# A change to a kernel

A Trainium2 kernel in Tile. Each change is traced through the code before it is run; then its result is given, and at the end why.

## The inputs

From the reference program:

~~~python
D_MODEL = 1024
BATCH = 1
SEQ = 256
DEPTH = 1
DEC_BATCH = 1
DEC_SEQ = 1024
PAST_LEN = 256
GRID_W = 64
N_HEADS = 8
N_KV_HEADS = 2
HEAD_DIM = 64
GROUP = N_HEADS // N_KV_HEADS
ATTN_W = N_HEADS * HEAD_DIM
KV_W = N_KV_HEADS * HEAD_DIM
WINDOW = 128
ATTN_SCALE = HEAD_DIM ** -0.5
ROPE_BASE = 10000.0
ROPE_PAIRS_AXIS = HEAD_DIM // 4
D_RNN = 512
N_RNN_BLOCKS = 8
RNN_BLOCK = D_RNN // N_RNN_BLOCKS
CONV_W = 4
CONV_LEFT = 2
RG_C = 8.0
D_MIX = ATTN_W + D_RNN
D_IN = ATTN_W + 2 * KV_W + 2 * D_RNN
N_MOD = 6
PEER_HEADS = 8
N_KEYS = 128
N_EXPERTS = N_KEYS * N_KEYS
PEER_DQ = 256
PEER_TOPK = 16
PEER_BLOCK = 128
EPS = 1e-6
kernel_name = "hymba_rglru_swa_peer_diffusion_step"
_drawn_inputs = setup_inputs
def setup_inputs(seed: int = 0) -> dict:
    key = jax.random.key(seed)
    ks = jax.random.split(key, 32)
    f32 = jnp.float32
    nrm = lambda k, shape, s: jax.random.normal(k, shape, f32) * s
    a0 = jax.random.uniform(ks[13], (DEPTH, 2, D_RNN), f32, 0.9, 0.999)
    sig = a0 ** (1.0 / RG_C)
    rg_lambda = jnp.log(sig) - jnp.log1p(-sig)
    return {
        "x_prompt": nrm(ks[0], (BATCH, SEQ, D_MODEL), 1.0),
        "x_sample": nrm(ks[1], (DEC_BATCH, DEC_SEQ, D_MODEL), 1.0),
        "cache_k": nrm(ks[2], (DEC_BATCH, DEPTH, PAST_LEN, N_KV_HEADS, HEAD_DIM), 1.0),
        "cache_v": nrm(ks[3], (DEC_BATCH, DEPTH, PAST_LEN, N_KV_HEADS, HEAD_DIM), 1.0),
        "state_rnn": nrm(ks[4], (DEC_BATCH, DEPTH, 2, D_RNN), 0.5),
        "c": nrm(ks[5], (DEC_BATCH, D_MODEL), 1.0),
        "c_ctx": nrm(ks[6], (D_MODEL,), 1.0),
        "w_mod": nrm(ks[7], (DEPTH, D_MODEL, N_MOD * D_MODEL), 0.5 * D_MODEL ** -0.5),
        "b_mod": nrm(ks[8], (DEPTH, N_MOD * D_MODEL), 0.02),
        "g_norm_mix": 1.0 + nrm(ks[9], (DEPTH, D_MODEL), 0.1),
        "g_norm_ffn": 1.0 + nrm(ks[10], (DEPTH, D_MODEL), 0.1),
        "w_in": nrm(ks[11], (DEPTH, D_MODEL, D_IN), D_MODEL ** -0.5),
        "conv_w": nrm(ks[12], (DEPTH, CONV_W, D_RNN), CONV_W ** -0.5),
        "conv_b": nrm(ks[14], (DEPTH, D_RNN), 0.02),
        "rg_w_a": nrm(ks[15], (DEPTH, 2, N_RNN_BLOCKS, RNN_BLOCK, RNN_BLOCK), RNN_BLOCK ** -0.5),
        "rg_b_a": nrm(ks[16], (DEPTH, 2, D_RNN), 0.02),
        "rg_w_i": nrm(ks[17], (DEPTH, 2, N_RNN_BLOCKS, RNN_BLOCK, RNN_BLOCK), RNN_BLOCK ** -0.5),
        "rg_b_i": nrm(ks[18], (DEPTH, 2, D_RNN), 0.02),
        "rg_lambda": rg_lambda,
        "attn_sink": nrm(ks[19], (DEPTH, N_HEADS), 0.5),
        "w_out": nrm(ks[20], (DEPTH, D_MIX, D_MODEL), D_MIX ** -0.5),
        "peer_w_query": nrm(ks[21], (DEPTH, D_MODEL, PEER_HEADS, PEER_DQ), D_MODEL ** -0.5),
        "peer_sub_keys": nrm(ks[22], (DEPTH, PEER_HEADS, 2, N_KEYS, PEER_DQ // 2), (PEER_DQ // 2) ** -0.5),
        "peer_u": nrm(ks[23], (DEPTH, N_EXPERTS, D_MODEL), D_MODEL ** -0.5),
        "peer_v": nrm(ks[24], (DEPTH, N_EXPERTS, D_MODEL), PEER_HEADS ** -0.5),
        "g_final": 1.0 + nrm(ks[25], (D_MODEL,), 0.1),
    }
def setup_inputs(seed=0):
    import zlib
    import numpy as np
    out = dict(_drawn_inputs(seed))
    spreads = {}
    factors = {'cache_k': 5.086,
     'cache_v': 4.367,
     'g_norm_ffn': 3.041,
     'rg_b_a': 8.0,
     'rg_b_i': 7.58,
     'attn_sink': 35.495}
    for name, (base, spread) in spreads.items():
        noise = np.random.default_rng([zlib.crc32(name.encode()), seed]).standard_normal(out[name].shape)
        drawn = base * np.exp(spread * noise) if base else spread * noise
        out[name] = __import__('jax').numpy.asarray(drawn.astype(out[name].dtype))
    for name, factor in factors.items():
        out[name] = (out[name] * factor).astype(out[name].dtype)
    return out
~~~

## The kernel

This version passes the check below.

~~~python
from contextlib import ExitStack
import numpy as np
import concourse.bass as bass
import concourse.tile as tile
from concourse import mybir
from concourse._compat import with_exitstack
F32 = mybir.dt.float32
F32R = mybir.dt.float32r
F16 = mybir.dt.float16
BF16 = mybir.dt.bfloat16
I32 = mybir.dt.int32
U32 = mybir.dt.uint32
AF = mybir.ActivationFunctionType
OP = mybir.AluOpType
AX = mybir.AxisListType
PSUM = bass.MemoryType.PSUM
DRAM = bass.MemoryType.DRAM
P = 128
D = 1024
KD = D // P
S_CTX = 256
S_LAT = 1024
N_CTX = S_CTX // P
N_LAT = S_LAT // P
NT = N_CTX + N_LAT
NH = 8
HD = 64
GRID_W = 64
NEXP = 16384
EPS = 1e-6
BIG = 3.0e38
MASKED = -1.0e30
SCALE = HD ** -0.5
SEGS = [(0, 1, 16), (1, 1, 8), (2, 1, 5), (3, 1, 4), (4, 1, 3), (5, 3, 2), (8, 8, 1)]
NC = sum(n * b for _, n, b in SEGS)
CSTEP = 32768.0
N_DENSE = 0
N_GATHER = N_LAT - N_DENSE
TD = N_DENSE * P
@with_exitstack
def body(ctx: ExitStack, tc: tile.TileContext, i, o):
    nc = tc.nc
    V, A, T, G = nc.vector, nc.scalar, nc.tensor, nc.gpsimd
    def pool(es, name, bufs=1, **kw):
        return es.enter_context(tc.tile_pool(name=name, bufs=bufs, reuse_waits="tile", **kw))
    const = pool(ctx, "const", side="right")
    keep = pool(ctx, "keep", side="right")
    dram = pool(ctx, "dram", space=DRAM)
    def load(name, shape, p=const, dt=F32):
        t = p.tile(shape, dt, name=name)
        nc.sync.dma_start(t, i[name])
        return t
    ident = load("ident", [P, P])
    cvec = load("cvec", [P, KD, 2])
    gmix = load("gmix", [P, KD])
    chan = load("chan", [P, 4, 15])
    sink = load("sink", [P, NH])
    ctab = load("ctab", [P, NC])
    nhalf = const.tile([P, 1], F32, name="nhalf")
    V.memset(nhalf, -0.5)
    nsink = const.tile([P, NH], F32, name="nsink")
    V.tensor_scalar(nsink, sink, -1.0, None, op0=OP.mult)
    x1d = [dram.tile([P, D], F32, name=f"x1d{t}") for t in range(NT)]
    h2d = [dram.tile([P, D], F32, name=f"h2d{t}") for t in range(NT)]
    modd = dram.tile([2, 4 * D], F32, name="modd")
    a1 = const.tile([P, KD, 2], F32, name="a1")
    b1 = const.tile([P, KD, 2], F32, name="b1")
    lru = const.tile([P, 4, 8], F32, name="lru")
    def split(hi, lo, src, eng=None):
        A.activation(hi, src, AF.Copy)
        (eng or V).tensor_tensor(lo, src, hi, op=OP.subtract)
    def mm3(out, lhs, rhs, first, last):
        T.matmul(out, lhs[0], rhs[0], start=first, stop=False)
        T.matmul(out, lhs[0], rhs[1], start=False, stop=False)
        T.matmul(out, lhs[1], rhs[0], start=False, stop=last)
    def rstd_of(ss, p):
        m = p.tile([P, 1], F32, name="rs_m", bufs=3)
        V.tensor_scalar(m, ss, 1.0 / D, EPS, op0=OP.mult, op1=OP.add)
        r = p.tile([P, 1], F32, name="rs_r", bufs=3)
        G.tensor_tensor(r, m, nhalf, op=OP.pow)
        s = p.tile([P, 1], F32, name="rs_s", bufs=3)
        V.tensor_scalar(s, r, r, m, op0=OP.mult, op1=OP.mult)
        V.tensor_scalar(s, s, -0.5, 1.5, op0=OP.mult, op1=OP.add)
        V.tensor_tensor(r, r, s, op=OP.mult)
        return r
    def modulations():
        with ExitStack() as es:
            p1 = pool(es, "mod")
            ps = pool(es, "modp", 2, space=PSUM)
            bmod = load("bmod", [2, 6 * D], p1)
            gffn = load("gffn", [2, D], p1)
            sig = p1.tile([P, KD, 2], F32, name="sig")
            A.activation(sig, cvec, AF.Tanh, scale=0.5)
            V.tensor_scalar(sig, sig, 0.5, 0.5, op0=OP.mult, op1=OP.add)
            V.tensor_tensor(sig, cvec, sig, op=OP.mult)
            modr = p1.tile([2, 6 * D], F32, name="modr")
            for n in range(12):
                w = p1.tile([P, KD, 512], F32, name="w", bufs=4)
                for k in range(0, KD, 4):
                    nc.sync.dma_start(w[:, k:k + 4], i["w_mod"][n, :, k:k + 4])
                p = ps.tile([2, 512], F32, name="p")
                for k in range(KD):
                    T.matmul(p, sig[:, k, :], w[:, k, :], start=(k == 0), stop=(k == KD - 1))
                V.tensor_tensor(modr[:, n * 512:(n + 1) * 512], p, bmod[:, n * 512:(n + 1) * 512], op=OP.add)
                if n == 3:
                    pc = ps.tile([P, 2 * KD, 2], F32, name="pc", bufs=1)
                    for v in range(2 * KD):
                        T.transpose(pc[:, v, :], modr[:, v * P:(v + 1) * P], ident[:2, :2])
                    V.tensor_copy(b1, pc[:, 0:KD])
                    V.tensor_scalar(a1, pc[:, KD:2 * KD], 1.0, None, op0=OP.add)
                    V.tensor_tensor(a1, a1, gmix[:, :, None].to_broadcast([P, KD, 2]), op=OP.mult)
            V.scalar_tensor_tensor(modr[:, 4 * D:5 * D], modr[:, 4 * D:5 * D], 1.0, gffn, op0=OP.add, op1=OP.mult)
            nc.sync.dma_start(modd, modr[:, 2 * D:6 * D])
    def mod_row(t, cond, v):
        nc.sync.dma_start(t, modd[cond:cond + 1, v * D:(v + 1) * D].to_broadcast([P, D]))
        return t
    def lru_constants():
        with ExitStack() as es:
            lt = pool(es, "lt")
            lam = chan[:, :, 9:11]
            z, q, r, acc = (lt.tile([P, 4, 2], F32, name=f"l{n}") for n in range(4))
            V.tensor_scalar(q, lam, -1.0, None, op0=OP.mult)
            V.tensor_tensor(z, lam, q, op=OP.min)
            A.activation(z, z, AF.Exp)
            V.tensor_scalar(r, z, 2.0, None, op0=OP.add)
            V.reciprocal(r, r)
            V.tensor_tensor(z, z, r, op=OP.mult)
            V.tensor_tensor(r, z, z, op=OP.mult)
            V.tensor_scalar(acc, r, 1.0 / 17, 1.0 / 15, op0=OP.mult, op1=OP.add)
            for n in (13, 11, 9, 7, 5, 3, 1):
                V.tensor_tensor(acc, acc, r, op=OP.mult)
                V.tensor_scalar(acc, acc, 1.0 / n, None, op0=OP.add)
            V.tensor_tensor(acc, acc, z, op=OP.mult)
            V.tensor_scalar(q, q, 0.0, None, op0=OP.max)
            V.scalar_tensor_tensor(acc, acc, 2.0, q, op0=OP.mult, op1=OP.add)
            V.tensor_scalar(lru[:, :, 0:2], acc, -4.0, None, op0=OP.mult)
            V.tensor_scalar(lru[:, :, 2:4], acc, 4.0, None, op0=OP.mult)
            V.tensor_scalar(lru[:, :, 4:8], chan[:, :, 5:9], 0.5, None, op0=OP.mult)
    def front(cond):
        lat = cond == 1
        S, n, x_in, pre = ((S_CTX, N_CTX, i["x_prompt"], "c"), (S_LAT, N_LAT, i["x_sample"], "l"))[cond]
        t_0 = N_CTX if lat else 0
        NB = min(512, S)
        with ExitStack() as fs:
            fo = pool(fs, pre + "fo")
            qT = fo.tile([P, 4, S], F32, name="qT")
            gy = fo.tile([P, 4, S], F32, name="gy")
            with ExitStack() as es:
                fi = pool(es, pre + "fi")
                kT = fi.tile([P, S], F32, name="kT")
                vv = fi.tile([P, n, P], F32, name="vv")
                xr = fi.tile([P, 4, S + 3], F32, name="xr")
                project(cond, pre, S, n, x_in, NB, qT, gy, kT, vv, xr)
                if lat:
                    rotate(pre, qT, kT)
                with ExitStack() as e2:
                    lr = pool(e2, pre + "lr")
                    at = pool(e2, pre + "at")
                    ps = pool(e2, pre + "ps", space=PSUM)
                    recur(cond, lr, ps, S, NB, gy, xr)
                    attend(cond, at, ps, S, n, qT, kT, vv)
            finish(cond, pre, S, n, t_0, x_in, qT, gy)
    def project(cond, pre, S, n, x_in, NB, qT, gy, kT, vv, xr):
        lat = cond == 1
        with ExitStack() as es:
            hp = pool(es, pre + "hp")
            ps = pool(es, pre + "pp", 2, space=PSUM)
            hh = hp.tile([P, KD, S], F32R, name="hh")
            hl = hp.tile([P, KD, S], F32R, name="hl")
            for t in range(n):
                ts = slice(t * P, (t + 1) * P)
                x = hp.tile([P, D], F32, name="x", bufs=2)
                nc.sync.dma_start(x, x_in[ts, :])
                f = hp.tile([P, KD, P], F32, name="f", bufs=2)
                ss = hp.tile([P, 1], F32, name="ss", bufs=2)
                A.activation(f.rearrange("p k t -> p (k t)"), x, AF.Square, accum_out=ss)
                rs = rstd_of(ss, hp)
                V.tensor_scalar(x, x, rs, None, op0=OP.mult)
                for kk in range(2):
                    p = ps.tile([P, 4, P], F32, name="tr")
                    for k in range(4):
                        T.transpose(p[:, k, :], x[:, (kk * 4 + k) * P:(kk * 4 + k + 1) * P], ident)
                    for k in range(4):
                        kc = kk * 4 + k
                        A.activation(f[:, kc, :], p[:, k, :], AF.Identity,
                                     scale=a1[:, kc, cond:cond + 1], bias=b1[:, kc, cond:cond + 1])
                split(hh[:, :, ts], hl[:, :, ts], f)
            V.memset(xr[:, :, 0:2], 0.0)
            V.memset(xr[:, :, S + 2:S + 3], 0.0)
            for m in (6, 7, 8, 9, 10, 11, 12, 13, 4, 5, 0, 1, 2, 3):
                w = hp.tile([P, KD, P], F32, name="w", bufs=2)
                nc.sync.dma_start(w, i["w_in"][m])
                wh = hp.tile([P, KD, P], F32R, name="wh", bufs=2)
                wl = hp.tile([P, KD, P], F32R, name="wl", bufs=2)
                split(wh, wl, w)
                for b in range(S // NB):
                    bs = slice(b * NB, (b + 1) * NB)
                    p = ps.tile([P, NB], F32, name="mm", bufs=3)
                    for k in range(KD):
                        mm3(p, (wh[:, k], wl[:, k]), (hh[:, k, bs], hl[:, k, bs]), k == 0, k == KD - 1)
                    if m < 4:
                        A.activation(qT[:, m, bs], p, AF.Copy)
                    elif m == 4:
                        A.activation(kT[:, bs], p, AF.Copy)
                    elif m == 5:
                        vT = hp.tile([P, NB], F32, name="vT", bufs=1)
                        A.activation(vT, p, AF.Copy)
                        pt = ps.tile([P, NB // P, P], F32, name="tr")
                        for t in range(NB // P):
                            T.transpose(pt[:, t, :], vT[:, t * P:(t + 1) * P], ident)
                        V.tensor_copy(vv[:, b * NB // P:(b + 1) * NB // P, :], pt)
                    elif m < 10:
                        A.activation(xr[:, m - 6, 2 + b * NB:2 + (b + 1) * NB], p, AF.Copy)
                    else:
                        A.activation(gy[:, m - 10, bs], p, AF.Gelu_apprx_tanh)
            if not lat:
                pt = ps.tile([P, n, P], F32, name="tr")
                for t in range(n):
                    T.transpose(pt[:, t, :], kT[:, t * P:(t + 1) * P], ident)
                kk = hp.tile([P, n, P], F32, name="kk")
                V.tensor_copy(kk, pt)
                nc.sync.dma_start(o["new_k"].rearrange("(t p) c -> p t c", p=P), kk)
                nc.sync.dma_start(o["new_v"].rearrange("(t p) c -> p t c", p=P), vv)
    def rotate(pre, qT, kT):
        with ExitStack() as es:
            hp = pool(es, pre + "ro")
            ps = pool(es, pre + "rp", 2, space=PSUM)
            cosT = load("cosT", [P, S_LAT], hp)
            sinT = load("sinT", [P, S_LAT], hp)
            swap = load("swap", [P, P], hp)
            for m in (4, 0, 1, 2, 3):
                for b in range(2):
                    bs = slice(b * 512, (b + 1) * 512)
                    src = kT[:, bs] if m == 4 else qT[:, m, bs]
                    p = ps.tile([P, 512], F32, name="mm")
                    T.matmul(p, swap, src, start=True, stop=True)
                    t1 = hp.tile([P, 512], F32, name="t1", bufs=2)
                    V.tensor_tensor(t1, p, sinT[:, bs], op=OP.mult)
                    G.tensor_tensor(src, src, cosT[:, bs], op=OP.mult)
                    V.tensor_tensor(src, src, t1, op=OP.add)
    def recur(cond, st, ps, S, NB, gy, xr):
        lat = cond == 1
        fin = st.tile([P, 4, 2], F32, name="fin")
        for c in range(4):
            xc = st.tile([P, S], F32, name="xc", bufs=2)
            V.tensor_scalar(xc, xr[:, c, 0:S], chan[:, c, 0:1], chan[:, c, 4:5], op0=OP.mult, op1=OP.add)
            for j in range(1, 4):
                V.scalar_tensor_tensor(xc, xr[:, c, j:j + S], chan[:, c, j:j + 1], xc, op0=OP.mult, op1=OP.add)
            hs = []
            for d in range(2):
                wg = st.tile([P, 2, P], F32, name="wg", bufs=2)
                nc.sync.dma_start(wg, i["w_rg"][d, c])
                av = st.tile([P, S], F32, name="av", bufs=2)
                gi = st.tile([P, S], F32, name="gi", bufs=2)
                bv = st.tile([P, S], F32, name=f"bv{d}")
                for b in range(S // NB):
                    bs = slice(b * NB, (b + 1) * NB)
                    for g, dst in ((0, av), (1, gi)):
                        p = ps.tile([P, NB], F32, name="gate", bufs=1)
                        T.matmul(p, wg[:, g, :], xc[:, bs], start=True, stop=True)
                        A.activation(dst[:, bs], p, AF.Tanh, scale=0.5, bias=lru[:, c, 4 + 2 * g + d:5 + 2 * g + d])
                nl = lru[:, c, d:d + 1]
                pl = lru[:, c, 2 + d:3 + d]
                A.activation(bv, av, AF.Tanh, scale=pl, bias=pl)
                A.activation(av, av, AF.Exp, scale=nl, bias=nl)
                tv = st.tile([P, S], F32, name="tv")
                V.tensor_scalar(tv, bv, 2.0, 2.0, op0=OP.mult, op1=OP.add)
                V.reciprocal(tv, tv)
                V.tensor_tensor(bv, bv, tv, op=OP.mult)
                A.activation(bv, bv, AF.Sqrt)
                V.scalar_tensor_tensor(gi, gi, 1.0, xc, op0=OP.add, op1=OP.mult)
                V.tensor_tensor(gi, bv, gi, op=OP.mult)
                init = chan[:, c, 11 + d:12 + d] if lat else 0.0
                if d == 0:
                    V.tensor_tensor_scan(bv, av, gi, init, op0=OP.mult, op1=OP.add)
                else:
                    V.tensor_tensor_scan(bv[:, ::-1], av[:, ::-1], gi[:, ::-1], init, op0=OP.mult, op1=OP.add)
                hs.append(bv)
            if not lat:
                V.tensor_copy(fin[:, c, 0:1], hs[0][:, S - 1:S])
                V.tensor_copy(fin[:, c, 1:2], hs[1][:, 0:1])
            V.tensor_tensor(hs[0], hs[0], hs[1], op=OP.add)
            V.tensor_tensor(gy[:, c, :], hs[0], gy[:, c, :], op=OP.mult)
        if not lat:
            nc.sync.dma_start(o["new_rnn"], fin)
    def attend(cond, st, ps, S, n, qT, kT, vv):
        lat = cond == 1
        base = S_CTX if lat else 0
        if lat:
            kc = load("kcT", [P, S_CTX], st)
            vc = load("vc", [P, 2, P], st)
            maskf = load("maskf", [P, 2, P], st)
            identb = st.tile([P, P], BF16, name="identb")
            V.tensor_copy(identb, ident)
            maskb = st.tile([P, 2, P], BF16, name="maskb")
            V.tensor_copy(maskb, maskf)
        for t in range(n):
            ts = slice(t * P, (t + 1) * P)
            lo, hi = (max(t - 1, 0), min(t + 1, n - 1)) if lat else (0, n - 1)
            W = (hi - lo + 1) * P + base
            H2 = W // 2
            nk = W // P
            for g in range(2):
                gs = slice(g * 64, g * 64 + 64)
                pr = st.tile([P, 4, W], F32, name="pr", bufs=2)
                negm = st.tile([P, 4], F32, name="negm", bufs=2)
                sums = st.tile([P, 4], F32, name="sums", bufs=2)
                den = st.tile([P, 4], F32, name="den", bufs=2)
                for c in range(4):
                    h = g * 4 + c
                    s = ps.tile([P, 2, 512], F32, name="s", bufs=2)
                    qh = qT[gs, c, ts]
                    for bank in range(2):
                        c0, c1 = bank * H2, (bank + 1) * H2
                        mms = []
                        if c0 < base:
                            e = min(c1, base)
                            mms.append((0, e - c0, qh, kc[gs, c0:e]))
                        if c1 > base:
                            b0 = max(c0, base)
                            k0 = lo * P - base
                            mms.append((b0 - c0, H2, qh, kT[gs, k0 + b0:k0 + c1]))
                        if lat:
                            for blk, mi in ((t - 1, 0), (t + 1, 1)):
                                if lo <= blk <= hi:
                                    m0 = base + (blk - lo) * P
                                    b0, e = max(m0, c0), min(m0 + P, c1)
                                    if b0 < e:
                                        mms.append((b0 - c0, e - c0, identb, maskb[:, mi, b0 - m0:e - m0]))
                        for x, (u0, u1, lhs, rhs) in enumerate(mms):
                            T.matmul(s[:, bank, u0:u1], lhs, rhs, start=(x == 0), stop=(x == len(mms) - 1),
                                     skip_group_check=True)
                    V.reduce_max(den[:, c:c + 1], s[:, :, :H2], axis=AX.XY)
                    V.tensor_scalar(negm[:, c:c + 1], den[:, c:c + 1], -SCALE, nsink[:, h:h + 1], op0=OP.mult, op1=OP.min)
                    A.activation(pr[:, c].rearrange("p (b w) -> p b w", b=2), s[:, :, :H2], AF.Exp,
                                 bias=negm[:, c:c + 1], scale=SCALE, accum_out=sums[:, c:c + 1])
                V.tensor_tensor(den, sink[:, g * 4:g * 4 + 4], negm, op=OP.add)
                A.activation(den, den, AF.Exp)
                V.tensor_tensor(den, den, sums, op=OP.add)
                V.reciprocal(den, den)
                for c in range(4):
                    G.tensor_scalar(pr[:, c], pr[:, c], den[:, c:c + 1], None, op0=OP.mult)
                po = ps.tile([P, 4, P], F32, name="po", bufs=1)
                for j in range(nk):
                    pt = ps.tile([P, 4, P], F32, name="pt", bufs=2)
                    for c in range(4):
                        T.transpose(pt[:, c], pr[:, c, j * P:(j + 1) * P], ident)
                    pT = st.tile([P, 4, P], F32, name="pT", bufs=3)
                    A.activation(pT, pt, AF.Copy)
                    if lat and j < 2:
                        vb = vc[:, j, gs]
                    else:
                        vb = vv[:, lo + j - (2 if lat else 0), gs]
                    T.matmul(po[gs], vb, pT, start=(j == 0), stop=(j == nk - 1))
                A.activation(qT[gs, :, ts], po[gs], AF.Copy)
    def finish(cond, pre, S, n, t_0, x_in, qT, gy):
        with ExitStack() as es:
            wp = pool(es, pre + "wo")
            ps = pool(es, pre + "po", 2, space=PSUM)
            ga1, sh2, a2 = (mod_row(wp.tile([P, D], F32, name=f"mod{v}"), cond, v) for v in range(3))
            woh, wol = [], []
            for k in range(KD):
                w = wp.tile([P, D], F32, name="w", bufs=2)
                nc.sync.dma_start(w, i["w_out"][k])
                wh = wp.tile([P, D], F32R, name=f"wh{k}")
                wl = wp.tile([P, D], F32R, name=f"wl{k}")
                split(wh, wl, w)
                woh.append(wh)
                wol.append(wl)
            for t in range(n):
                ts = slice(t * P, (t + 1) * P)
                oh = wp.tile([P, KD, P], F32R, name="oh", bufs=2)
                ol = wp.tile([P, KD, P], F32R, name="ol", bufs=2)
                split(oh[:, 0:4], ol[:, 0:4], qT[:, :, ts])
                split(oh[:, 4:8], ol[:, 4:8], gy[:, :, ts])
                x = wp.tile([P, D], F32, name="x", bufs=2)
                nc.sync.dma_start(x, x_in[ts, :])
                h2 = wp.tile([P, D], F32, name="h2", bufs=2)
                for hf in range(2):
                    cols = slice(hf * 512, (hf + 1) * 512)
                    p = ps.tile([P, 512], F32, name="mm", bufs=3)
                    for k in range(KD):
                        mm3(p, (oh[:, k], ol[:, k]), (woh[k][:, cols], wol[k][:, cols]), k == 0, k == KD - 1)
                    V.tensor_tensor(h2[:, cols], p, ga1[:, cols], op=OP.mult)
                    V.tensor_tensor(x[:, cols], h2[:, cols], x[:, cols], op=OP.add)
                nc.sync.dma_start(x1d[t_0 + t], x)
                ss = wp.tile([P, 1], F32, name="ss", bufs=2)
                A.activation(h2, x, AF.Square, accum_out=ss)
                rs = rstd_of(ss, wp)
                V.scalar_tensor_tensor(h2, x, rs, a2, op0=OP.mult, op1=OP.mult)
                V.tensor_tensor(h2, h2, sh2, op=OP.add)
                nc.sync.dma_start(h2d[t_0 + t], h2)
    def transpose_h2(st, ps, hh, hl, tiles):
        for n, t in enumerate(tiles):
            ts = slice(n * P, (n + 1) * P)
            h2 = st.tile([P, D], F32, name="h2", bufs=2)
            nc.sync.dma_start(h2, h2d[t])
            for kk in range(2):
                p = ps.tile([P, 4, P], F32, name="tr", bufs=2)
                for k in range(4):
                    T.transpose(p[:, k], h2[:, (kk * 4 + k) * P:(kk * 4 + k + 1) * P], ident)
                split(hh[:, kk * 4:kk * 4 + 4, ts], hl[:, kk * 4:kk * 4 + 4, ts], p)
    def retrieve(pre, tiles, sink_of):
        n = len(tiles)
        N = n * P
        nb = -(-N // 512)
        NB = N // nb
        with ExitStack() as es:
            st = pool(es, pre + "r")
            ps = pool(es, pre + "rp", 2, space=PSUM)
            hh = st.tile([P, KD, N], F32R, name="hh")
            hl = st.tile([P, KD, N], F32R, name="hl")
            transpose_h2(st, ps, hh, hl, tiles)
            keys = load("keysT", [P, 16, P], st)
            qs = st.tile([P, 16, N], F32, name="qs")
            for m in range(16):
                w = st.tile([P, KD, P], F32, name="w", bufs=2)
                nc.sync.dma_start(w, i["w_query"][m])
                wh = st.tile([P, KD, P], F32R, name="wh", bufs=2)
                wl = st.tile([P, KD, P], F32R, name="wl", bufs=2)
                split(wh, wl, w)
                for b in range(nb):
                    bs = slice(b * NB, (b + 1) * NB)
                    p = ps.tile([P, NB], F32, name="mm")
                    for k in range(KD):
                        mm3(p, (wh[:, k], wl[:, k]), (hh[:, k, bs], hl[:, k, bs]), k == 0, k == KD - 1)
                    A.activation(qs[:, m, bs], p, AF.Copy)
            for x, t in enumerate(tiles):
                vals = st.tile([P, 16, 16], F32, name="vals", bufs=2)
                idxs = st.tile([P, 16, 16], U32, name="idxs", bufs=2)
                for qd in range(4):
                    s = ps.tile([P, 4, P], F32, name="sc", bufs=3)
                    for j in range(4):
                        T.matmul(s[:, j], qs[:, qd * 4 + j, x * P:(x + 1) * P], keys[:, qd * 4 + j], start=True, stop=True)
                    for j in range(4):
                        v, ix = vals[:, qd * 4 + j], idxs[:, qd * 4 + j]
                        V.max(v[:, 0:8], s[:, j])
                        V.max_index(ix[:, 0:8], v[:, 0:8], s[:, j])
                        rest = st.tile([P, P], F32, name="rest", bufs=2)
                        V.match_replace(out=rest, in_to_replace=v[:, 0:8], in_values=s[:, j], imm_value=-BIG)
                        V.max(v[:, 8:16], rest)
                        V.max_index(ix[:, 8:16], v[:, 8:16], rest)
                sink_of(t, *combine(st, vals, idxs))
    def combine(st, vals, idxs):
        v1, v2 = (vals.rearrange("p (h s) k -> p h s k", s=2)[:, :, s, :] for s in range(2))
        idf = st.tile([P, 16, 16], F32, name="idf")
        V.tensor_copy(idf, idxs)
        i1, i2 = (idf.rearrange("p (h s) k -> p h s k", s=2)[:, :, s, :] for s in range(2))
        V.tensor_scalar(i1, i1, 128.0, 1.0, op0=OP.mult, op1=OP.add)
        cand = st.tile([P, NH, NC], F32, name="cand")
        key = st.tile([P, NH, NC], F32, name="key")
        off = 0
        for a0, na, nb in SEGS:
            for dst, x, y in ((cand, v1, v2), (key, i1, i2)):
                V.tensor_tensor(dst[:, :, off:off + na * nb].rearrange("p h (a b) -> p h a b", b=nb),
                                x[:, :, a0:a0 + na, None].to_broadcast([P, NH, na, nb]),
                                y[:, :, None, 0:nb].to_broadcast([P, NH, na, nb]), op=OP.add)
            off += na * nb
        left = st.tile([P, NH, NC], F32, name="left")
        top = st.tile([P, NH, 16], F32, name="top")
        for h in range(NH):
            V.max(top[:, h, 0:8], cand[:, h, :])
            V.match_replace(out=left[:, h, :], in_to_replace=top[:, h, 0:8], in_values=cand[:, h, :], imm_value=-BIG)
            V.max(top[:, h, 8:16], left[:, h, :])
            V.match_replace(out=left[:, h, :], in_to_replace=top[:, h, 8:16], in_values=left[:, h, :], imm_value=-BIG)
        nm = st.tile([P, NH, 16], F32, name="nm")
        V.tensor_tensor(nm, top, top[:, :, 0:1].to_broadcast([P, NH, 16]), op=OP.subtract)
        A.activation(nm, nm, AF.Exp)
        z = st.tile([P, NH], F32, name="z")
        V.reduce_sum(z, nm, axis=AX.X)
        V.reciprocal(z, z)
        V.tensor_tensor(cand, cand, top[:, :, 0:1].to_broadcast([P, NH, NC]), op=OP.subtract)
        A.activation(cand, cand, AF.Exp)
        V.tensor_tensor(cand, cand, z[:, :, None].to_broadcast([P, NH, NC]), op=OP.mult)
        flat = lambda x: x.rearrange("p h c -> p (h c)")
        ctb = ctab[:, None, :].to_broadcast([P, NH, NC])
        parts = [key]
        for n in range(2):
            bits = st.tile([P, NH, NC], I32, name="bits")
            if n == 0:
                V.tensor_scalar(bits, cand.bitcast(I32), 15, None, op0=OP.logical_shift_right)
            else:
                V.tensor_scalar(bits, cand.bitcast(I32), 32767, None, op0=OP.bitwise_and)
            pf = st.tile([P, NH, NC], F32, name=f"pf{n}")
            V.tensor_copy(pf, bits)
            V.tensor_scalar(pf, pf, 1.0, None, op0=OP.add)
            parts.append(pf)
        got = []
        for n, part in enumerate(parts):
            V.tensor_tensor(part, part, ctb, op=OP.add)
            V.scalar_tensor_tensor(flat(part), flat(left), -0.5 * BIG, flat(part), op0=OP.is_le, op1=OP.mult)
            srt = st.tile([P, NH, 16], F32, name="srt")
            for h in range(NH):
                V.max(srt[:, h, 0:8], part[:, h, :])
                rest = st.tile([P, NC], F32, name="rest2", bufs=2)
                V.match_replace(out=rest, in_to_replace=srt[:, h, 0:8], in_values=part[:, h, :], imm_value=0.0)
                V.max(srt[:, h, 8:16], rest)
            w = st.tile([P, NH, 16], I32, name=f"wi{n}")
            V.tensor_scalar(srt, srt, -1.0, None, op0=OP.add)
            V.tensor_copy(w, srt)
            V.tensor_scalar(w, w, NEXP - 1 if n == 0 else 32767, None, op0=OP.bitwise_and)
            got.append(w.rearrange("p h k -> p (h k)"))
        return got
    def weight_of(gw, hi, lo):
        V.tensor_scalar(hi, hi, 15, None, op0=OP.logical_shift_left)
        V.tensor_tensor(gw.bitcast(I32), hi, lo, op=OP.bitwise_or)
    picks = {}
    def to_gather(t, eid, hi, lo):
        e = keep.tile([P, P], I32, name=f"eid{t}")
        V.tensor_copy(e, eid)
        gw = keep.tile([P, P], F32, name=f"gw{t}")
        weight_of(gw, hi, lo)
        picks[t] = (e, gw)
    gat = pool(ctx, "gat", side="right")
    NROW = 6
    KB = 16
    def row():
        return gat.tile([P, D], F32, name="row", bufs=NROW)
    def final(t, cond, y):
        ga2 = mod_row(row(), cond, 3)
        x1 = row()
        nc.sync.dma_start(x1, x1d[t])
        V.tensor_tensor(y, y, ga2, op=OP.mult)
        V.tensor_tensor(x1, y, x1, op=OP.add)
        ss = gat.tile([P, 1], F32, name="ss", bufs=2)
        A.activation(ga2, x1, AF.Square, accum_out=ss)
        rs = rstd_of(ss, gat)
        gfin = row()
        nc.sync.dma_start(gfin, i["gfin"][None, :].to_broadcast([P, D]))
        V.scalar_tensor_tensor(x1, x1, rs, gfin, op0=OP.mult, op1=OP.mult)
        if cond:
            nc.sync.dma_start(o["y_sample"][(t - N_CTX) * P:(t - N_CTX + 1) * P, :], x1)
        else:
            nc.sync.dma_start(o["y_prompt"][t * P:(t + 1) * P, :], x1)
    def mix(t):
        eid, gw = picks[t]
        h2 = gat.tile([P, D], F32, name="h2")
        nc.sync.dma_start(h2, h2d[t])
        acc = gat.tile([P, D], F32, name="acc")
        for b in range(P // KB):
            act = gat.tile([P, KB], F32, name="act", bufs=2)
            for j in range(KB):
                k = b * KB + j
                u = row()
                G.indirect_dma_start(out=u, out_offset=None, in_=i["peer_u"],
                                     in_offset=bass.IndirectOffsetOnAxis(ap=eid[:, k:k + 1], axis=0))
                V.scalar_tensor_tensor(u, u, 1.0, h2, op0=OP.mult, op1=OP.mult, accum_out=act[:, j:j + 1])
            w = gat.tile([P, KB], F32, name="w", bufs=2)
            A.activation(w, act, AF.Gelu_apprx_tanh)
            V.tensor_tensor(w, w, gw[:, b * KB:(b + 1) * KB], op=OP.mult)
            for j in range(KB):
                k = b * KB + j
                v = row()
                G.indirect_dma_start(out=v, out_offset=None, in_=i["peer_v"],
                                     in_offset=bass.IndirectOffsetOnAxis(ap=eid[:, k:k + 1], axis=0))
                if k == 0:
                    V.tensor_scalar(acc, v, w[:, j:j + 1], None, op0=OP.mult)
                else:
                    V.scalar_tensor_tensor(acc, v, w[:, j:j + 1], acc, op0=OP.mult, op1=OP.add)
        final(t, int(t >= N_CTX), acc)
    modulations()
    lru_constants()
    front(0)
    retrieve("c", range(N_CTX), to_gather)
    front(1)
    for t in range(N_CTX):
        mix(t)
    retrieve("g", range(N_CTX, N_CTX + 4), to_gather)
    retrieve("h", range(N_CTX + 4, N_CTX + 8), to_gather)
    for t in range(N_CTX, NT):
        mix(t)
def rope_tables():
    rows = S_LAT // GRID_W
    row = np.repeat(np.arange(rows, dtype=np.float32), GRID_W)
    col = np.tile(np.arange(GRID_W, dtype=np.float32), rows)
    na = HD // 4
    inv = np.power(np.float32(10000.0), -np.arange(na, dtype=np.float32) / np.float32(na)).astype(np.float32)
    ang = np.concatenate([row[:, None] * inv, col[:, None] * inv], axis=-1).astype(np.float32)
    cos, sin = np.cos(ang).T, np.sin(ang).T
    return (np.concatenate([cos] * 4).astype(np.float32),
            np.concatenate([-sin, sin, -sin, sin]).astype(np.float32))
def layout(x):
    f = np.float32
    c = np.ascontiguousarray
    a = {}
    a["ident"] = np.eye(P, dtype=f)
    sw = np.zeros((P, P), f)
    for m in range(P):
        sw[m ^ 32, m] = 1.0
    a["swap"] = sw
    q, k = np.arange(P)[:, None], np.arange(P)[None, :]
    a["maskf"] = c(np.stack([np.where(k >= q, 0.0, MASKED), np.where(k <= q, 0.0, MASKED)], 1).astype(f))
    a["ctab"] = c(np.broadcast_to(np.arange(NC, dtype=f) * f(CSTEP), (P, NC)))
    a["cosT"], a["sinT"] = (c(t) for t in rope_tables())
    cond = np.stack([x["c_ctx"], x["c"][0]], -1)
    a["cvec"] = c(cond.reshape(KD, P, 2).transpose(1, 0, 2))
    a["bmod"] = c(np.broadcast_to(x["b_mod"][0], (2, 6 * D)))
    a["gmix"] = c(x["g_norm_mix"][0].reshape(KD, P).T)
    a["gffn"] = c(np.broadcast_to(x["g_norm_ffn"][0], (2, D)))
    a["gfin"] = c(x["g_final"])
    rows = [x["conv_w"][0], x["conv_b"][0][None], x["rg_b_a"][0], x["rg_b_i"][0], x["rg_lambda"][0],
            x["state_rnn"][0, 0], np.zeros((2, 512), f)]
    a["chan"] = c(np.concatenate(rows).reshape(15, 4, P).transpose(2, 1, 0))
    a["sink"] = c(np.broadcast_to(x["attn_sink"][0], (P, NH)))
    a["w_mod"] = c(x["w_mod"][0].reshape(KD, P, 12, 512).transpose(2, 1, 0, 3))
    heads = [h for m in range(4) for h in (m, m + 4)]
    w_in = x["w_in"][0]
    wq = w_in[:, :512].reshape(D, NH, HD)[:, heads].reshape(D, 512)
    w_in = np.concatenate([wq, w_in[:, 512:]], 1)
    a["w_in"] = c(w_in.reshape(KD, P, 14, P).transpose(2, 1, 0, 3))
    w_out = x["w_out"][0]
    wo = np.concatenate([w_out[:512].reshape(NH, HD, D)[heads].reshape(512, D), w_out[512:]])
    a["w_out"] = c(wo.reshape(KD, P, D))
    rg = np.zeros((2, 4, P, 2, P), f)
    for g, name in enumerate(("rg_w_a", "rg_w_i")):
        w = x[name][0].reshape(2, 4, 2, 64, 64)
        rg[:, :, :64, g, :64] = w[:, :, 0]
        rg[:, :, 64:, g, 64:] = w[:, :, 1]
    a["w_rg"] = rg
    a["w_query"] = c(x["peer_w_query"][0].reshape(KD, P, 16, P).transpose(2, 1, 0, 3))
    a["keysT"] = c(x["peer_sub_keys"][0].reshape(16, P, P).transpose(2, 0, 1))
    a["kcT"] = c(x["cache_k"][0, 0].reshape(S_CTX, P).T)
    a["vc"] = c(x["cache_v"][0, 0].reshape(2, P, P).transpose(1, 0, 2))
    a["x_prompt"] = c(x["x_prompt"][0])
    a["x_sample"] = c(x["x_sample"][0])
    a["peer_u"] = c(x["peer_u"][0])
    a["peer_v"] = c(x["peer_v"][0])
    return a
OUTS = {"y_prompt": (S_CTX, D), "y_sample": (S_LAT, D), "new_k": (S_CTX, P), "new_v": (S_CTX, P), "new_rnn": (P, 4, 2)}
def kernel(**inputs):
    import concourse.bacc as bacc
    from concourse.bass_utils import run_bass_kernel_spmd
    nc = bacc.Bacc("TRN2", target_bir_lowering=False, num_devices=1)
    arrays = layout({k: np.asarray(v) for k, v in inputs.items()})
    i = {n: nc.dram_tensor(f"in_{n}", a.shape, mybir.dt.from_np(a.dtype), kind="ExternalInput").ap()
         for n, a in arrays.items()}
    o = {n: nc.dram_tensor(f"out_{n}", s, F32, kind="ExternalOutput").ap() for n, s in OUTS.items()}
    with tile.TileContext(nc) as tc:
        body(tc, i, o)
    r = run_bass_kernel_spmd(nc, [{f"in_{n}": a for n, a in arrays.items()}], core_ids=[0])
    g = {n: r.results[0][f"out_{n}"] for n in OUTS}
    return (g["y_prompt"].reshape(1, S_CTX, D), g["y_sample"].reshape(1, S_LAT, D),
            g["new_k"].reshape(1, 1, S_CTX, 2, HD), g["new_v"].reshape(1, 1, S_CTX, 2, HD),
            g["new_rnn"].transpose(2, 1, 0).reshape(1, 1, 2, 512))
~~~

## The check

Each version is built for the chip and then run in the instruction-level simulator with its race detector on. The run must end, and the outputs must be finite and agree with the reference within bounds. A version can fail by a data race, a semaphore race, a deadlock, NaN or inf, wrong values, a read of memory that it has not written, or a refusal by the build. The simulator fills memory that was never written with NaN and refuses most reads of bytes that still belong to an earlier tile. Tile gives a tile its slot at its first write; tiles of one tag take their slots in the order in which the code first writes them, while other ready work may be reordered; a deadlock over slots is found when the kernel is built.

## Change 1, to the kernel above

~~~diff
--- before.py
+++ after.py
@@ -34,9 +34,12 @@
 SEGS = [(0, 1, 16), (1, 1, 8), (2, 1, 5), (3, 1, 4), (4, 1, 3), (5, 3, 2), (8, 8, 1)]
 NC = sum(n * b for _, n, b in SEGS)
 CSTEP = 32768.0
-N_DENSE = 0
+N_DENSE = 5
 N_GATHER = N_LAT - N_DENSE
 TD = N_DENSE * P
+N_RES = 2
+GROUP = 4
+G_SCALE = 32768.0
 @with_exitstack
 def body(ctx: ExitStack, tc: tile.TileContext, i, o):
     nc = tc.nc
@@ -400,7 +403,7 @@
                 for k in range(4):
                     T.transpose(p[:, k], h2[:, (kk * 4 + k) * P:(kk * 4 + k + 1) * P], ident)
                 split(hh[:, kk * 4:kk * 4 + 4, ts], hl[:, kk * 4:kk * 4 + 4, ts], p)
-    def retrieve(pre, tiles, sink_of):
+    def retrieve(pre, tiles, consumer):
         n = len(tiles)
         N = n * P
         nb = -(-N // 512)
@@ -408,28 +411,31 @@
         with ExitStack() as es:
             st = pool(es, pre + "r")
             ps = pool(es, pre + "rp", 2, space=PSUM)
-            hh = st.tile([P, KD, N], F32R, name="hh")
-            hl = st.tile([P, KD, N], F32R, name="hl")
-            transpose_h2(st, ps, hh, hl, tiles)
             keys = load("keysT", [P, 16, P], st)
             qs = st.tile([P, 16, N], F32, name="qs")
-            for m in range(16):
-                w = st.tile([P, KD, P], F32, name="w", bufs=2)
-                nc.sync.dma_start(w, i["w_query"][m])
-                wh = st.tile([P, KD, P], F32R, name="wh", bufs=2)
-                wl = st.tile([P, KD, P], F32R, name="wl", bufs=2)
-                split(wh, wl, w)
-                for b in range(nb):
-                    bs = slice(b * NB, (b + 1) * NB)
-                    p = ps.tile([P, NB], F32, name="mm")
-                    for k in range(KD):
-                        mm3(p, (wh[:, k], wl[:, k]), (hh[:, k, bs], hl[:, k, bs]), k == 0, k == KD - 1)
-                    A.activation(qs[:, m, bs], p, AF.Copy)
+            with ExitStack() as e2:
+                sq = pool(e2, pre + "rq")
+                hh = sq.tile([P, KD, N], F32R, name="hh")
+                hl = sq.tile([P, KD, N], F32R, name="hl")
+                transpose_h2(sq, ps, hh, hl, tiles)
+                for m in range(16):
+                    w = sq.tile([P, KD, P], F32, name="w", bufs=2)
+                    nc.sync.dma_start(w, i["w_query"][m])
+                    wh = sq.tile([P, KD, P], F32R, name="wh", bufs=2)
+                    wl = sq.tile([P, KD, P], F32R, name="wl", bufs=2)
+                    split(wh, wl, w)
+                    for b in range(nb):
+                        bs = slice(b * NB, (b + 1) * NB)
+                        p = ps.tile([P, NB], F32, name="mm")
+                        for k in range(KD):
+                            mm3(p, (wh[:, k], wl[:, k]), (hh[:, k, bs], hl[:, k, bs]), k == 0, k == KD - 1)
+                        A.activation(qs[:, m, bs], p, AF.Copy)
+            take = consumer(es, ps)
             for x, t in enumerate(tiles):
                 vals = st.tile([P, 16, 16], F32, name="vals", bufs=2)
                 idxs = st.tile([P, 16, 16], U32, name="idxs", bufs=2)
                 for qd in range(4):
-                    s = ps.tile([P, 4, P], F32, name="sc", bufs=3)
+                    s = ps.tile([P, 4, P], F32, name="sc")
                     for j in range(4):
                         T.matmul(s[:, j], qs[:, qd * 4 + j, x * P:(x + 1) * P], keys[:, qd * 4 + j], start=True, stop=True)
                     for j in range(4):
@@ -440,7 +446,7 @@
                         V.match_replace(out=rest, in_to_replace=v[:, 0:8], in_values=s[:, j], imm_value=-BIG)
                         V.max(v[:, 8:16], rest)
                         V.max_index(ix[:, 8:16], v[:, 8:16], rest)
-                sink_of(t, *combine(st, vals, idxs))
+                take(t, x, *combine(st, vals, idxs))
     def combine(st, vals, idxs):
         v1, v2 = (vals.rearrange("p (h s) k -> p h s k", s=2)[:, :, s, :] for s in range(2))
         idf = st.tile([P, 16, 16], F32, name="idf")
@@ -505,12 +511,130 @@
         V.tensor_scalar(hi, hi, 15, None, op0=OP.logical_shift_left)
         V.tensor_tensor(gw.bitcast(I32), hi, lo, op=OP.bitwise_or)
     picks = {}
-    def to_gather(t, eid, hi, lo):
-        e = keep.tile([P, P], I32, name=f"eid{t}")
-        V.tensor_copy(e, eid)
-        gw = keep.tile([P, P], F32, name=f"gw{t}")
-        weight_of(gw, hi, lo)
-        picks[t] = (e, gw)
+    def to_gather(es, ps):
+        def take(t, x, eid, hi, lo):
+            e = keep.tile([P, P], I32, name=f"eid{t}")
+            V.tensor_copy(e, eid)
+            gw = keep.tile([P, P], F32, name=f"gw{t}")
+            weight_of(gw, hi, lo)
+            picks[t] = (e, gw)
+        return take
+    gd = dram.tile([64, P, max(TD, P), 2], F32, name="gd")
+    TB = 16
+    SB = 64
+    def to_dense(es, ps):
+        gb = pool(es, "gb")
+        iota = gb.tile([P, P], F16, name="iota16")
+        iof = load("iota", [P, P], gb)
+        V.tensor_copy(iota, iof)
+        four = "p t (k j) -> p t k j"
+        def pairs(t, ts):
+            return t[:, ts, None, :].to_broadcast([P, TB, 64, 2])
+        def take(t, x, eid, hi, lo):
+            gw = gb.tile([P, P], F32, name="gw")
+            weight_of(gw, hi, lo)
+            k1i = gb.tile([P, P], I32, name="k1i")
+            V.tensor_scalar(k1i, eid, 7, None, op0=OP.logical_shift_right)
+            V.tensor_scalar(eid, eid, 127, None, op0=OP.bitwise_and)
+            k1 = gb.tile([P, P], F32, name="k1")
+            k2 = gb.tile([P, P], F32, name="k2")
+            V.tensor_copy(k1, k1i)
+            V.tensor_copy(k2, eid)
+            p = ps.tile([P, 4, P], F32, name="tr")
+            for n, src in enumerate((k1, k2, gw)):
+                T.transpose(p[:, n], src, ident)
+            k1t, k2t, gh, gl = (gb.tile([P, P, 2], F16, name=f"tw{n}") for n in range(4))
+            both = lambda n: p[:, n, :, None].to_broadcast([P, P, 2])
+            A.activation(k1t, both(0), AF.Copy)
+            A.activation(k2t, both(1), AF.Copy)
+            A.activation(gh, both(2), AF.Copy, scale=G_SCALE)
+            V.scalar_tensor_tensor(gl, both(2), G_SCALE, gh, op0=OP.mult, op1=OP.subtract)
+            for sb in range(P // SB):
+                stg = gb.tile([P, 64, SB, 2], F32, name="stg", bufs=2)
+                for tb in range(sb * SB, (sb + 1) * SB, TB):
+                    ts = slice(tb, tb + TB)
+                    o1, o2, oh = (gb.tile([P, TB, P], F16, name=f"oh{n}", bufs=2) for n in range(3))
+                    io = iota[:, None, :].to_broadcast([P, TB, P]).rearrange(four, j=2)
+                    V.tensor_tensor(o1.rearrange(four, j=2), io, pairs(k1t, ts), op=OP.is_equal)
+                    V.tensor_tensor(o2.rearrange(four, j=2), io, pairs(k2t, ts), op=OP.is_equal)
+                    V.tensor_tensor(oh.rearrange(four, j=2), o2.rearrange(four, j=2), pairs(gh, ts), op=OP.mult)
+                    V.tensor_tensor(o2.rearrange(four, j=2), o2.rearrange(four, j=2), pairs(gl, ts), op=OP.mult)
+                    for q in range(0, TB, 4):
+                        p = ps.tile([P, 4, P], F32, name="g")
+                        for r in range(4):
+                            T.matmul(p[:, r], o1[:, q + r], oh[:, q + r], start=True, stop=False)
+                            T.matmul(p[:, r], o1[:, q + r], o2[:, q + r], start=False, stop=True)
+                        u = tb - sb * SB + q
+                        A.activation(stg.rearrange("p g t j -> p t g j")[:, u:u + 4],
+                                     p.rearrange("p t (g j) -> p t g j", j=2), AF.Copy, scale=1.0 / G_SCALE)
+                c0 = x * P + sb * SB
+                nc.sync.dma_start(gd[:, :, c0:c0 + SB, :].rearrange("g p t j -> p g t j"), stg)
+        return take
+    def dense(tiles):
+        nb = -(-TD // 512)
+        NB = TD // nb
+        with ExitStack() as es:
+            st = pool(es, "de")
+            hh = st.tile([P, KD, TD], F32R, name="hh")
+            hl = st.tile([P, KD, TD], F32R, name="hl")
+            with ExitStack() as e2:
+                tp = pool(e2, "dt")
+                transpose_h2(tp, pool(e2, "dtp", 2, space=PSUM), hh, hl, tiles)
+            wk = pool(es, "dw")
+            ps = pool(es, "dp", space=PSUM)
+            res = [[ps.tile([P, 512], F32, name=f"res{x}{hf}") for hf in range(2)] for x in range(N_RES)]
+            acc = [st.tile([P, D], F32, name=f"acc{x}") for x in range(N_RES, N_DENSE)]
+            for c0 in range(0, P, GROUP):
+                group = []
+                for c in range(c0, c0 + GROUP):
+                    u = wk.tile([P, KD, P], F32, name="u", bufs=2)
+                    nc.sync.dma_start(u, i["ut"][c])
+                    uh = wk.tile([P, KD, P], F32R, name="uh", bufs=2)
+                    ul = wk.tile([P, KD, P], F32R, name="ul", bufs=2)
+                    split(uh, ul, u, G)
+                    v = wk.tile([P, D], F32, name="v", bufs=2)
+                    nc.sync.dma_start(v, i["peer_v"].rearrange("(a b) d -> b a d", b=P)[c])
+                    vh = wk.tile([P, D], F32R, name="vh", bufs=GROUP + 1)
+                    vl = wk.tile([P, D], F32R, name="vl", bufs=GROUP + 1)
+                    split(vh, vl, v)
+                    if c % 2 == 0:
+                        gt = wk.tile([P, TD, 2], F32, name="gt", bufs=2)
+                        nc.sync.dma_start(gt, gd[c // 2])
+                    a = wk.tile([P, TD], F32, name="a", bufs=2)
+                    for b in range(nb):
+                        bs = slice(b * NB, (b + 1) * NB)
+                        p = ps.tile([P, NB], F32, name="u", bufs=2)
+                        for k in range(KD):
+                            mm3(p, (uh[:, k], ul[:, k]), (hh[:, k, bs], hl[:, k, bs]), k == 0, k == KD - 1)
+                        A.activation(a[:, bs], p, AF.Gelu_apprx_tanh)
+                    V.tensor_tensor(a, a, gt[:, :, c % 2], op=OP.mult)
+                    ah = wk.tile([P, TD], F32R, name="ah", bufs=GROUP + 1)
+                    al = wk.tile([P, TD], F32R, name="al", bufs=GROUP + 1)
+                    split(ah, al, a)
+                    group.append((c, ah, al, vh, vl))
+                for x in range(N_DENSE):
+                    xs = slice(x * P, (x + 1) * P)
+                    for hf in range(2):
+                        cols = slice(hf * 512, (hf + 1) * 512)
+                        p = res[x][hf] if x < N_RES else ps.tile([P, 512], F32, name="rot", bufs=2)
+                        for c, ah, al, vh, vl in group:
+                            first = c == (0 if x < N_RES else c0)
+                            last = c == (P - 1 if x < N_RES else c0 + GROUP - 1)
+                            mm3(p, (ah[:, xs], al[:, xs]), (vh[:, cols], vl[:, cols]), first, last)
+                        if x >= N_RES:
+                            y = acc[x - N_RES][:, cols]
+                            if c0 == 0:
+                                V.tensor_copy(y, p)
+                            else:
+                                V.tensor_tensor(y, p, y, op=OP.add)
+            for x, t in enumerate(tiles):
+                if x < N_RES:
+                    y = row()
+                    for hf in range(2):
+                        A.activation(y[:, hf * 512:(hf + 1) * 512], res[x][hf], AF.Copy)
+                else:
+                    y = acc[x - N_RES]
+                final(t, 1, y)
     gat = pool(ctx, "gat", side="right")
     NROW = 6
     KB = 16
@@ -565,9 +689,12 @@
     front(1)
     for t in range(N_CTX):
         mix(t)
-    retrieve("g", range(N_CTX, N_CTX + 4), to_gather)
-    retrieve("h", range(N_CTX + 4, N_CTX + 8), to_gather)
-    for t in range(N_CTX, NT):
+    gt = range(N_CTX, N_CTX + N_GATHER)
+    dt = range(N_CTX + N_GATHER, NT)
+    retrieve("g", gt, to_gather)
+    retrieve("d", dt, to_dense)
+    dense(dt)
+    for t in gt:
         mix(t)
 def rope_tables():
     rows = S_LAT // GRID_W
@@ -623,6 +750,8 @@
     a["vc"] = c(x["cache_v"][0, 0].reshape(2, P, P).transpose(1, 0, 2))
     a["x_prompt"] = c(x["x_prompt"][0])
     a["x_sample"] = c(x["x_sample"][0])
+    a["iota"] = c(np.broadcast_to(np.arange(P, dtype=f), (P, P)))
+    a["ut"] = c(x["peer_u"][0].reshape(P, P, KD, P).transpose(1, 3, 2, 0))
     a["peer_u"] = c(x["peer_u"][0])
     a["peer_v"] = c(x["peer_v"][0])
     return a
~~~

### Trace

**Step 1, the hunks.**
- Constants: `N_DENSE = 5`, so `N_GATHER = 3` and `TD = 640`; new `N_RES = 2`, `GROUP = 4`, `G_SCALE = 32768.0`.
- `retrieve`: the projection buffers `hh, hl, w, wh, wl, h2` move to an inner pool that closes early. `sc` drops from 3 to 2 buffers. `consumer(es, ps)` returns `take(t, x, ...)`.
- `to_gather`: same body, wrapped.
- New DRAM tile `gd` [64,128,640,2].
- `to_dense`: pool `gb`, PSUM tags `tr` and `g`, DMAs into `gd`.
- `dense`: pools `de, dt, dtp, dw, dp`; PSUM tags `res00..res11`, `u`, `rot`.
- Driver: `gt` = tiles 2..4, `dt` = tiles 5..9.
- `layout`: inputs `iota` and `ut`.

**Step 2, PSUM banks.** In `retrieve("d")` the tags are `tr` 2 (`bufs=2` in `transpose_h2`, the pool default of 2 in `take`), `mm` 2, `sc` 2 and `g` 2, which is 8 of 8. With `sc` at 3 it would be 9, so that reduction is needed. In `dense`, four `res` banks, `u` 2 and `rot` 2 give 8; `dtp` lies in `e2`, which closes before `dp` opens. The widths are N=384 (nb=1, NB=384) and N=640 (nb=2, NB=320), both under 512.

**Step 3, SBUF.** The right side, padded to 32 B, is const 1440, keep 5 x 1024 = 5120, and gat 24576 + 4096 + 4096 + 128 + 128 + 64 + 288 = 33376. That makes 39936.
`dense`: hh and hl 40960, acc 3 x 4096 = 12288, u/uh/ul 24576, v 8192, vh/vl 40960, gt 10240, a 5120, ah/al 25600. The sum is 167936, and with the right side 207872.
The old `project` for the latent held 57392 + 108896 = 166288 beside a right side of 45056, or 211344, and it built. So 207872 fits, also under about 212,800.
`retrieve("d")` with `gb`: `st` is 8192 + 40960 + 5120 + 14176 = 68448. `gb` is 256 + 512 + 2048 + 2048 + 65536 (stg) + 24576 (oh) = 94976. The total with the right side is 203360. The earlier phase has `st` 68448 plus `sq` 40960 + 24576 + 8192, less than that.

**Step 4, does `gb` overlay live `sq` bytes?** `take = consumer(es, ps)` runs after `e2` closes. The last readers of `hh`, `hl` are the projection matmuls. Tile makes new writers wait on the releases of those tiles. `qs` and `keys` are in `st`, which stays open.

**Step 5, the one-hots.** `eid` is k1*128+k2 masked to 14 bits. `k1i` is eid>>7 and the in-place mask with 127 comes after it, so k1 reads the unmasked value. Values up to 127 are exact in fp16. Three transposes give [slot, token]. Does `both` see a rebound `p`, since `p = ps.tile(... name="g")` reassigns the captured variable? All four calls of `both` precede the `sb` loop, so each uses the `tr` tile. `gl` reads one PSUM tensor and one SBUF tensor, which is legal for the Vector engine. A gate of at most 1 scales to 32768, below fp16's maximum; `gh + gl` keeps about 22 bits.
`oh = o2*gh` precedes the in-place `o2 *= gl` on the same tile, with a tracked dependency. Both matmul operands are fp16 and the output is fp32. The sum over 128 slots also adds repeats of one expert across heads, as the gather loop does.

**Step 6, accumulation in bank `g`.** Each `r` issues start then stop before the next `r` starts. The Trainium skill's PSUM page says a start clears the bits of the whole bank but no data; the earlier columns are already complete, so nothing is overwritten.

**Step 7, `gd` coverage.** `stg` index u runs 0,4,..,60 in each `sb`, filling 64 tokens x 64 g x 2 j. The first DMA is c0 = 0, a middle one x=2, sb=1 gives 320..383, the last x=4, sb=1 gives 576..639. So all 640 columns are written before `gt` reads `gd[c // 2]`; `gd` is a tracked DRAM tile, so the reads wait. Each run is 512 B, and 8192 runs over 16 engines is about 512 each.

**Step 8, layouts.** `gd[g, k1, t, j]` holds k2 = 2g+j. `ut` is [k2, d inner, KD, k1], so `ut[c]` contracts over d and outputs k1 rows. `peer_v` with `(a b) d -> b a d` at c gives expert a*128+c. `gt[:, :, c % 2]` is [k1, token]. All agree on k2 = c. The second matmul contracts k1 and gives [token, cols].

**Step 9, `dense` groups and slots.** `res` starts only at c=0 and stops at c=127, each in its own bank, so no other start clears its bits. `rot` starts at c0 and stops at c0+3. For c0=0 `tensor_copy` initialises `acc`; c0=4, 64 and 124 add.
Do `vh`, `ah` with 5 slots deadlock? Group 0 holds four; c=4 takes the fifth; c=5 waits for c=0's slot, released by group 0's output matmuls. Those need only `rot` slots, freed by V copies placed earlier in code. Nothing in that chain depends on c=5. `gt` with 2 slots is allocated at even c and used for two c's.

**Step 10, engines.** `split(uh, ul, u, G)` puts a subtract on GpSimd with all operands in SBUF, so the PSUM ban is not touched. The Trainium skill does not say how GpSimd treats a float32r output; the same 4-byte subtract runs on Vector elsewhere. Vector operands all start at partition 0.

**Step 11, the tail.** `final` uses `row` for ga2, x1, gfin and, for x<2, y: four of 6 slots. `row` and `final` are defined before `dense` is called. Tiles 5..9 come from `dense`, 2..4 from `mix`, 0..1 as before; every output row is written. `picks` has 0..4.

**Step 12, weighing.** No fault is found. The riskiest new access is the read of `gd[c // 2]`, closed by the coverage of `gd[:, :, c0:c0 + SB, :]` over ten DMAs; next is the full 8-bank PSUM use, closed by `sc` falling to 2. The remaining doubt is the GpSimd float32r subtract. The forecast is that this version passes.

Verdict before the run: it passes the check (chance of passing: 86 in 100).

### Result

The version passed the check.

## Why change 1 passed

A near version deadlocked:

~~~text
DeadlockException: Deadlock detected!
Tile h2_29915 (needed by I-29916, InstDMACopy from kernel.py::662) is waiting for a slot of tag 'h2' (without tag= or offset=, a tile's tag is its name) of pool 'gat' (bufs=1); all of that tag's slots are held by h2_28580.
Tile iota_11501 (needed by I-11504, InstTensorCopy from kernel.py::529) is waiting for a slot of tag 'iota' (without tag= or offset=, a tile's tag is its name) of pool 'gb' (bufs=1); all of that tag's slots are held by iota_11502.
[cut]
~~~

From that version to this one:

~~~diff
--- before.py
+++ after.py
@@ -525,5 +525,5 @@
     def to_dense(es, ps):
         gb = pool(es, "gb")
-        iota = gb.tile([P, P], F16, name="iota")
+        iota = gb.tile([P, P], F16, name="iota16")
         iof = load("iota", [P, P], gb)
         V.tensor_copy(iota, iof)
~~~

The easiest place to break is the start of `to_dense`. Pool `gb` is opened as `pool(es, "gb")`, so `bufs=1`, and a tile without `tag=` or `offset=` takes its name as tag. `load("iota", [P, P], gb)` makes its tile with `name=name`, so its tag is `iota`. The fp16 copy is `gb.tile([P, P], F16, name="iota16")`, a different tag, so each tile has its own slot and `V.tensor_copy(iota, iof)` can hold both.

In the near version both were named `iota`. The load is the first write and takes the single slot. The copy then needs that slot for its output, while the slot is freed only after the copy has read `iof`. The message says this: `iota_11501`, needed by `InstTensorCopy` I-11504, waits, and the slot is held by `iota_11502`. That `iota_11502` is the loaded tile follows from the code. The wait of `h2_29915` in `gat` is likely a consequence: `h2_28580` belongs to an earlier `mix`, whose work cannot finish being placed.

The rule, one slot per tag at `bufs=1`, comes from the message and the pool code. The deadlock is found when the kernel is built, so the near version gives no program. The space sum of `retrieve("d")`, 203360 bytes, and the eight PSUM banks also hold.

On a chip. No chip run of this version is shown, and a pass in the simulator leaves that open.

The trace in hindsight. The forecast was right, but no step decided the riskiest point: the trace never examined the name of `iota16` against the name that `load` gives. Step 1 lists for `to_dense` only "pool `gb`, PSUM tags `tr` and `g`, DMAs into `gd`", and step 3 counts both tiles (256 + 512) without asking about their tags. Step 12 names `gd[c // 2]` as riskiest instead.

Step 3 is false in "57392 + 108896 = 166288" and "211344": `xr` takes 16432 bytes, padded to 16448, so the figures are 57408, 166304 and 211360. The conclusion stands.

The pass settles for the checker the float32r subtract on GpSimd, which step 10 left open, and the slot chain of step 9. Steps 2 and 7 recount correctly.

To carry over. When a change adds a tile beside a helper that names its tile after the input, check that the two names differ in a pool with `bufs=1`, above all when one instruction reads one tile and writes the other.
